# A change to a kernel

A Trainium2 kernel in Tile. Each change is traced through the code before it is run; then its result is given, and at the end why.

## The inputs

From the reference program:

~~~python
D_MODEL = 2048
BATCH = 1
SEQ = 256
DEPTH = 1
A_HEAD_DIM = 128
A_WIDTH = D_MODEL // 2
A_HEADS = A_WIDTH // A_HEAD_DIM
A_CHUNK = 64
B_HEAD_DIM = 128
B_WIDTH = D_MODEL // 2
B_HEADS = B_WIDTH // B_HEAD_DIM
Q_BLOCK = 128
D_FF = -(-(8 * D_MODEL) // (3 * 256)) * 256
N_IN = 4 * A_WIDTH + 3 * B_WIDTH + B_HEADS + 2 * D_MODEL
RMS_EPS = 1e-6
CHUNK = 64
N_META = 16
D_RWKV = 1024
RWKV_HEAD = 64
N_RWKV_HEADS = D_RWKV // RWKV_HEAD
D_DECAY_LORA = 64
D_AAA_LORA = 64
D_CONV = 1024
CONV_GROUP = 64
CONV_WIDTH = 3
LNX_EPS = 64e-5
RW_COLS = 4 * D_RWKV + D_DECAY_LORA + D_AAA_LORA
CV_COLS = 4 * D_CONV
IN_COLS = RW_COLS + CV_COLS
D_MIX = D_RWKV + D_CONV
_drawn_inputs = setup_inputs
def setup_inputs(seed=0):
    out = dict(first_inputs(seed))
    for name, value in second_inputs(seed + 1).items():
        if name != "x":
            out[name + "_2"] = value
    return out
def setup_inputs(seed=0):
    import zlib
    import numpy as np
    out = dict(_drawn_inputs(seed))
    spreads = {}
    factors = {'hgrn_norm_w': 4.455,
     'norm_mix_post': 2.983,
     'norm_ffn_pre': 3.057,
     'norm_ffn_post': 13.102,
     'w_lora_up_2': 5.448,
     'a0_2': 7.629,
     'k_k_2': 200.0,
     'k_a_2': 5.451,
     'lnx_g_2': 19.465,
     'lnx_b_2': 200.0,
     'b_fox_f': 5.033}
    for name, (base, spread) in spreads.items():
        noise = np.random.default_rng([zlib.crc32(name.encode()), seed]).standard_normal(out[name].shape)
        drawn = base * np.exp(spread * noise) if base else spread * noise
        out[name] = __import__('jax').numpy.asarray(drawn.astype(out[name].dtype))
    for name, factor in factors.items():
        out[name] = (out[name] * factor).astype(out[name].dtype)
    return out
~~~

## The kernel

This version passes the check below. Parts that the changes do not touch are left out, as marked.

~~~python
import math
from contextlib import ExitStack
import concourse.bass as bass
import concourse.tile as tile
from concourse import mybir
from concourse._compat import with_exitstack
from concourse.masks import make_identity
F32 = mybir.dt.float32
F32R = mybir.dt.float32r
U8 = mybir.dt.uint8
AF = mybir.ActivationFunctionType
ALU = mybir.AluOpType
AX = mybir.AxisListType
P = 128
D = 2048
S = 256
NM = 16
L = S + NM
KT = D // P
DFF = 5632
NH = 8
RMS_EPS = 1e-6
LNX_EPS = 64e-5
NEG = -1.0e30
WCH = 1024
# ... lines 26 to 29 left out
def bc_mid(ap, n):
    s = list(ap.shape)
    return ap.unsqueeze(1).to_broadcast([s[0], n] + s[1:])
# ... lines 33 to 41 left out
):
# ... lines 43 to 45 left out
    const = ctx.enter_context(tc.tile_pool(name="const", bufs=1))
    wpool = ctx.enter_context(tc.tile_pool(name="wpool", bufs=4))
# ... lines 48 to 50 left out
    dram = ctx.enter_context(tc.tile_pool(name="dram", bufs=1, space=bass.MemoryType.DRAM))
    def acc_bank():
        b = ps_acc.tile([P, 512], F32, name="acc")
        return b
    def mix_bank():
        b = ps_mix.tile([P, 512], F32, name="mx")
        return b
    queue = []
# ... lines 59 to 66 left out
    def pump(n):
        credit[0] = min(credit[0] + n, n)
        with ExitStack() as es:
# ... lines 70 to 72 left out
            while queue and credit[0] > 0.0:
                credit[0] -= step()
    def drain():
        while queue:
            step()
    rate = [0]
    behind = [None]
    mm_last = [None]
    def split(hi, lo, src, eng=dve):
        return (
            act.copy(hi, src),
            eng.tensor_tensor(lo, src, hi.bitcast(F32), ALU.subtract),
        )
    AHEAD = 3
    plan = []
    loaded = []
# ... lines 89 to 94 stand in the diff
            plan.append((w2, kts[k], min(ch, len(kts) - k), c0, ncol))
    def plan_cols(w2, c0, ncol, kts, width=512, ch=2):
        for c in range(c0, c0 + ncol, width):
            plan_super(w2, c, min(width, c0 + ncol - c), kts, ch)
    def load_chunk():
        w2, k0, nk, c0, ncol = plan[pos[0]]
        pos[0] += 1
        st = wpool.tile([P, WCH], F32, name="st", bufs=3)
        n = nk * ncol
        nc.sync.dma_start(
            st[:, :n].rearrange("p (k n) -> p k n", n=ncol),
            w2[k0 * P:(k0 + nk) * P, c0:c0 + ncol].rearrange("(k p) n -> p k n", p=P),
        )
        loaded.append((st[:, :n], ncol))
    def issue_chunk():
# ... lines 110 to 116 stand in the diff
            share = behind[0] is not None and queue and pos[0] % 3 == 0
            splits.append(split(wh, wl, st, pool if share else dve))
        ready.append(tuple(w.rearrange("p (k n) -> p k n", n=ncol) for w in (wh, wl)))
    def next_chunk(k0, c0, ncol):
        _, pk, nk, pc, pn = plan[pos[1]]
        assert (pk, pc, pn) == (k0, c0, ncol), (plan[pos[1]], k0, c0, ncol)
        pos[1] += 1
        while len(splits) < min(len(plan), pos[1] + AHEAD):
            issue_chunk()
        return nk, ready.pop(0)
    def feat_super(c0, ncol, nkt, hilo, n, evac):
        groups = [(m, min(P, ncol - m)) for m in range(0, ncol, P)]
        accs = [acc_bank() for _ in groups]
        k0 = 0
        while k0 < nkt:
            nk, (wh, wl) = next_chunk(k0, c0, ncol)
            ops = [hilo(k0 + k) for k in range(nk)]
            for i, ((m, mw), a) in enumerate(zip(groups, accs)):
                wide = 2 * n <= 512
                av = a[:mw, :2 * n].rearrange("p (a t) -> p a t", a=2) if wide else a[:mw, :n]
                for k in range(nk):
                    pair = ops[k]
                    first = k0 + k == 0
                    last = k0 + k == nkt - 1
                    if wide:
                        pe.matmul(av, wh[:, k, m:m + mw], pair, start=first, stop=False)
                        mm_last[0] = pe.matmul(
                            av[:, 1, :], wl[:, k, m:m + mw], pair[:, 0, :], start=False, stop=last
                        )
                    else:
                        pe.matmul(av, wh[:, k, m:m + mw], pair[:, 0, :], start=first, stop=False)
                        pe.matmul(av, wh[:, k, m:m + mw], pair[:, 1, :], start=False, stop=False)
                        mm_last[0] = pe.matmul(av, wl[:, k, m:m + mw], pair[:, 0, :], start=False, stop=last)
                if k0 + nk == nkt:
                    evac(i, av)
            k0 += nk
            pump(rate[0])
    def total(dst, ps):
        act.copy(dst, ps[:, 1, :])
        return dve.tensor_tensor(dst, ps[:, 0, :], dst, ALU.add)
# ... lines 157 to 181 stand in the diff
    ALL_KT = list(range(KT))
    plan_cols(w_in[0], 5120, 1024, ALL_KT)
    plan_cols(w_in[0], 4096, 1024, ALL_KT)
    plan_cols(w_in[0], 6144, 1032, ALL_KT, FC)
    for c in (1024, 0, 2048, 3072):
        plan_cols(w_in[0], c, 1024, ALL_KT)
    plan_cols(w_in[0], 9224, D, ALL_KT)
    plan_cols(w_in[0], 7176, D, ALL_KT)
    plan_cols(w_up_b[0], 0, D, ALL_KT[:8])
    plan_cols(w_up_a[0], 0, D, ALL_KT[:8])
    plan_cols(w_o[0], 0, D, ALL_KT)
# ... lines 193 to 199 stand in the diff
              1536, 512, 2560, 4736 + 1024, 4736 + 2048, 4736 + 3072, 4736):
        plan_super(w_in2[0], c, 512, ALL_KT)
    plan_cols(w_out[0], 0, D, OUT1_KT)
    plan_cols(w_out[0], 0, D, OUT2_KT)
    ident = const.tile([P, P], F32)
    make_identity(nc, ident)
    ones = const.tile([P, P], F32)
    dve.memset(ones, 1.0)
    eps_t = const.tile([P, 2], F32)
    dve.memset(eps_t[:, 0:1], RMS_EPS)
    dve.memset(eps_t[:, 1:2], LNX_EPS)
    eps_r = eps_t[:, 0:1]
    kpool = ctx.enter_context(tc.tile_pool(name="kpool", bufs=1, side="right"))
    mixers = ExitStack()
    cb1 = mixers.enter_context(tc.tile_pool(name="cb1", bufs=1, side="right"))
    tpool = mixers.enter_context(tc.tile_pool(name="tpool", bufs=1, side="right"))
    def T(i, dt=F32):
        t = tpool.tile([P, 2048], dt, name=f"t{i}")
        return t
    def T8(i, dt=F32):
        return T(i, dt).rearrange("p (k t) -> p k t", t=S)
# ... lines 221 to 223 left out
    scr = scr_stack.enter_context(tc.tile_pool(name="scr", bufs=2, side="right"))
    x2d = x[0]
# ... lines 226 to 228 left out
    rows = {}
# ... lines 230 to 233 left out
        rows[key] = (g, fill[g])
# ... lines 235 to 237 left out
    def pv(key, i, n=1):
        g, o = rows[key]
        return pcol[:, g, o + i:o + i + n]
# ... lines 241 to 246 left out
        for tb in range(2):
# ... lines 248 to 253 left out
    add_rows("ffn_post", r128(norm_ffn_post[0]), 0)
    add_rows("in_g", r128(norm_in_g[0]), 0)
# ... lines 256 to 259 left out
    load_x(512, 512)
    load_chunk()
    load_x(1024, 1024)
    pre_col = cb1.tile([P, 16], F32)
    b = mix_bank()
    pe.transpose(b[:, :16], pre_row, ident[:16, :16])
    hold.append(dve.tensor_copy(pre_col, b[:, :16]))
    def operand(n=S):
        t = apool.tile([P, KT, 2, n], F32R, name="opnd")
        return t
# ... lines 270 to 276 stand in the diff
            for tb in range(2):
                k = 2 * kp + j
                pe.transpose(
                    b[:, j * S + tb * P:j * S + (tb + 1) * P], xt[tb][:, k * P:(k + 1) * P], ident
                )
        bv = b.rearrange("p (k t) -> p k t", t=S)
# ... lines 283 to 289 stand in the diff
        issue_chunk()
    x_pairs = [2]
    def h_ops0(k):
        while x_pairs[0] < min(KT // 2, k // 2 + 3):
            x_pair(x_pairs[0])
            x_pairs[0] += 1
# ... lines 296 to 305 stand in the diff
        q = act.activation(dst, src, AF.Sqrt, scale=1.0 / D, bias=eps_r)
        dve.reciprocal(dst, dst)
        return q
    def spread(r2):
        dg_last[0] = dve.tensor_tensor(
            dg.rearrange("p (b t) -> p b t", t=P), bc_mid(ident, 2), bc(r2, P), ALU.mult
        )
        b = mix_bank()
        pe.matmul(b[:, :S], ones, dg, start=True, stop=True)
        return b[:, :S]
    def token_sums(b, parts):
        for tb in range(2):
            for i, t in enumerate(parts):
                pe.matmul(
                    b[:, tb:tb + 1], t[:, tb * P:(tb + 1) * P], ones[:, 0:1],
                    start=i == 0, stop=i == len(parts) - 1,
                )
    def row_scales():
        xsq = T(2)
        for tb in range(2):
            act.activation(xsq, xt[tb], AF.Square, accum_out=ssq[:, tb:tb + 1])
            yield
        inv_norm(rst, ssq)
# ... lines 329 to 339 stand in the diff
    add_rows("lb1", r128(hgrn_lb_logits[1]), 1)
    bfox = cb1.tile([P, NH], F32)
    nc.gpsimd.dma_start(bfox, b_fox_f[0].partition_broadcast(P))
    add_rows("mu", r128(mu_shift[0]), 1)
    add_rows("k_k", r128(k_k[0]), 1)
    add_rows("k_a", r128(k_a[0]), 1)
    add_rows("r_k", r_k[0].rearrange("(n a) b -> n (a b)", a=2), 1)
    add_rows("lnx_g", r128(lnx_g[0]), 1)
    add_rows("lnx_b", r128(lnx_b[0]), 1)
    for j in range(3):
        add_rows(f"conv{j}", r128(conv_w[0, j]), 1)
    cmask = cb1.tile([P, P], F32)
# ... lines 352 to 400 left out
    def params():
# ... lines 402 to 413 left out
        dve.tensor_scalar(lbt[:, 4, :], lbt[:, 3, :], -1.0, 1.0, ALU.mult, ALU.add)
        yield
    queue.append(params())
    def feat_section(c0, evac):
        for s in range(2):
            feat_super(c0 + 512 * s, 512, KT, h_ops0, S, lambda i, ps, s=s: evac(4 * s + i, ps))
    bk = T8(0)
    feat_section(5120, lambda j, ps: scaled(bk[:, j, :], ps, rr1))
    bq = T8(1)
    feat_section(4096, lambda j, ps: scaled(bq[:, j, :], ps, rr1))
    bv = T(2).rearrange("p (b n) -> p b n", n=1024)
    fz = cb1.tile([P, 5, 2, NH], F32)
    def ev_bv(s, tb, ps):
        n = min(FC, 1024 - FC * s)
        act.activation(bv[:, tb, FC * s:FC * s + n], ps[:, :n], AF.Copy, scale=rst[:, tb:tb + 1])
        if n < FC:
# ... lines 430 to 436 stand in the diff
    oa = T8(10)
    def pipeline(stages, n):
        for t in range(n + len(stages) - 1):
            for i in reversed(range(len(stages))):
                if 0 <= t - i < n:
                    stages[i](t - i)
                    yield
    exp_last = [None]
    def fox():
        dve.tensor_tensor(fz[:, 0], fz[:, 0], bc_mid(bfox, 2), ALU.add)
        act.activation(fz[:, 1], fz[:, 0], AF.Abs)
        act.activation(fz[:, 2], fz[:, 1], AF.Exp, scale=-1.0)
        act.activation(fz[:, 3], fz[:, 2], AF.Ln, bias=1.0)
        dve.tensor_scalar(fz[:, 4], fz[:, 0], 0.0, None, ALU.min)
        dve.tensor_tensor(fz[:, 4], fz[:, 4], fz[:, 3], ALU.subtract)
        yield
        b = mix_bank()
        for tb in range(2):
# ... lines 455 to 488 left out
        def turn(hd):
            lg = lgs.pop(hd)
            b = mix_bank()
            for j in range(3):
                pe.transpose(b[:, j * P:(j + 1) * P], lg[:, j * P:(j + 1) * P], ident)
            pt = pts[hd] = scr.tile([P, 3 * P], F32, name="pt", tag="pt")
            act.copy(pt, b[:, :3 * P])
# ... lines 496 to 527 left out
    hgrn_last = [None]
    def hgrn():
# ... lines 530 to 537 left out
        for g in range(2):
            hs = slice(4 * g, 4 * g + 4)
            bsc = None
            for lev in [128, 64, 32] + LEVELS:
# ... lines 542 to 549 left out
                lo = slice(0, lev)
                hi = slice(lev, 2 * lev) if lev == 128 else slice(lev - 1, 2 * lev)
# ... lines 552 to 605 left out
            for tb in range(2):
# ... lines 607 to 616 left out
                for h in range(4):
                    act.activation(on[:, h, :], b[:, h * P:(h + 1) * P], AF.Square, accum_out=st8[:, h:h + 1])
                hgrn_last[0] = act.activation(st8[:, 4:8], st8[:, 0:4], AF.Sqrt, scale=1.0 / P, bias=eps_r)
                dve.reciprocal(st8[:, 8:12], st8[:, 4:8])
                dve.tensor_tensor(on, b.rearrange("p (h n) -> p h n", n=P), bc(st8[:, 8:12], P), ALU.mult)
                yield
                b2 = mix_bank()
                for h in range(4):
                    pe.transpose(b2[:, h * P:(h + 1) * P], on[:, h, :], ident)
                ts = slice(tb * P, (tb + 1) * P)
                dve.scalar_tensor_tensor(
                    oa[:, hs, ts], b2.rearrange("p (h n) -> p h n", n=P), pv("hnw", 0),
                    ga_s[:, hs, ts], ALU.mult, ALU.mult,
                )
                yield
# ... lines 632 to 639 stand in the diff
    def ev_ag(j, ps):
        z = scr.tile([P, S], F32, name="z")
        scaled(z, ps, rr1)
# ... lines 643 to 849 stand in the diff
        b = mix_bank()
        for k in range(8):
            pe.transpose(b[:, k * NM:(k + 1) * NM], mrow[:, (8 * q + k) * P:(8 * q + k + 1) * P], ident[:NM, :NM])
        act.copy(mcol[:, 8 * q:8 * q + 8, :], b[:, :8 * NM].rearrange("p (k t) -> p k t", t=NM))
    msqt = msc[:, 1, :].rearrange("p (k t) -> p k t", t=NM)
    act.activation(msqt, mcol, AF.Square)
    mred = msc[:, 2, :NM]
    dve.tensor_reduce(mred, msqt.rearrange("p k t -> p t k"), AX.X, ALU.add)
    bm = mix_bank()
    pe.matmul(bm[:, :NM], ones, mred, start=True, stop=True)
# ... lines 860 to 869 stand in the diff
        n = L - t0
        if z is None:
            z = rw.tile([P, L], F32, name="z", bufs=2)
        dve.tensor_tensor(z[:, :n], ps, rr3[:, t0:], ALU.mult)
        om, mu = omu[:, mi:mi + 1], pv("mu", mi)
        if t0 == 0:
            act.activation(dst, z, AF.Copy, scale=om)
            dve.scalar_tensor_tensor(dst[:, 1:], z[:, :L - 1], mu, dst[:, 1:], ALU.mult, ALU.add)
        else:
            o = NM - t0
            act.activation(dst, z[:, o:n], AF.Copy, scale=om)
            dve.scalar_tensor_tensor(dst, z[:, o - 1:n - 1], mu, dst, ALU.mult, ALU.add)
    T14 = NM - 2
    def sec(c0, t0, evac):
        feat_super(c0, 512, KT, x_ops(t0), L - t0, evac)
    def k_proj(hf, ops, z):
        kT = kpool.tile([P, 4, L], F32, name="k")
        feat_super(1024 + 512 * hf, 512, KT, ops, L,
# ... lines 888 to 911 stand in the diff
    kT = k_proj(0, x_ops0, z_scr)
    drain()
    feat_super(4096, P, KT, x_ops(0), L, ev_lora)
    scr_stack.close()
    mixers.close()
    b2stack = ExitStack()
    mixpool = b2stack.enter_context(tc.tile_pool(name="mixpool", bufs=1, side="right"))
    mixt = mixpool.tile([P, KT, S], F32, name="mixt")
    rwstack = ExitStack()
    rw = rwstack.enter_context(tc.tile_pool(name="rw", bufs=1, side="right"))
    def r4(name, n=L, tag=""):
        t = rw.tile([P, 4, L], F32, name=name, tag=tag or name)
        return t[:, :, :n]
    def conv_half(hf):
# ... lines 926 to 966 left out
    def g_proj(hf):
        def ev(i, ps):
            g = rw.tile([P, S], F32, name="g", bufs=2)
            f = 4 * hf + i
            ev_shift(mixt[:, f, :], 24 + f, ps, T14)
            act.activation(g, mixt[:, f, :], AF.Sigmoid)
            pool.tensor_tensor(mixt[:, f, :], mixt[:, f, :], g, ALU.mult)
# ... lines 974 to 976 left out
    def rwkv(hf, kT, src):
# ... lines 978 to 1008 left out
        act.activation(tmp, tmp, AF.Exp, scale=-0.5)
        yield 0.6
        ein = r4("ein")
        act.activation(ein, sw, AF.Exp, scale=-EMH)
# ... lines 1013 to 1015 left out
        act.activation(sw, sw, AF.Exp, scale=EMH)
# ... lines 1017 to 1107 left out
        X = r4("X", tag="kk").rearrange("p a t -> p (a t)")[:72, :1024].rearrange("p (s t) -> p s t", t=32)
# ... lines 1109 to 1315 left out
        for _ in norm0:
# ... lines 1317 to 1352 left out
    for hf in range(2):
        if hf == 1:
            kT = k_proj(1, x_ops(0), lambda: None)
            drain()
        src = {}
# ... lines 1358 to 1368 left out
    def mix_ops(k):
        if k in (8, 9):
            ops = x0[:, k - 8]
        else:
            ops = mo[:, k]
        if k not in OUT1_KT:
            return ops
        while len(cut) < min(12, OUT1_KT.index(k) // 2 * 2 + 6):
            j = OUT1_KT[len(cut)]
            if j != 8:
                split_pair(mo[:, j:j + 2], mixt[:, j:j + 2, :])
            cut.extend((j, j + 1))
        return ops
    xt2 = [mixt[:, 8:12, :], mixt[:, 12:16, :], mixt[:, 0:4, :], rw.tile([P, 4, S], F32, name="x3", tag="u")]
    def x_cols(tb, s):
        return xt2[2 * tb + s // 2][:, 2 * (s % 2):2 * (s % 2) + 2, :].rearrange("p a t -> p (a t)")
    def ev_part(s, tb, ps):
        if s == 0 and tb == 0:
            for i in range(4):
# ... lines 1388 to 1394 stand in the diff
    nc.gpsimd.dma_start(gfr, norm_f_g.partition_broadcast(P))
    fs = rw.tile([P, 2, 8], F32, name="fs")
    def ev_out(s, tb, ps):
        xs = x_cols(tb, s)
        dve.tensor_tensor(xs, xs, ps, ALU.add)
        sqj = rw.tile([P, 512], F32, name="sqj", tag="s2", bufs=2)
        act.activation(sqj, xs, AF.Square, accum_out=fs[:, tb, s:s + 1])
        if s < 2 + tb:
            pool.tensor_tensor(xs, xs, gfr[:, 512 * s:512 * s + 512], ALU.mult)
    def finish_rows(tb):
        dve.tensor_reduce(fs[:, tb, 4:5], fs[:, tb, 0:4], AX.X, ALU.add)
        act.activation(fs[:, tb, 5:6], fs[:, tb, 4:5], AF.Sqrt, scale=1.0 / D, bias=eps_r)
        dve.reciprocal(fs[:, tb, 6:7], fs[:, tb, 5:6])
        rs = fs[:, tb, 6:7]
        for s in (0, 3, 1, 2):
            xs = x_cols(tb, s)
            if s >= 2 + tb:
                dve.scalar_tensor_tensor(xs, xs, rs, gfr[:, 512 * s:512 * s + 512], ALU.mult, ALU.mult)
            elif s == 1:
                act.activation(xs, xs, AF.Copy, scale=rs)
            else:
                dve.tensor_scalar(xs, xs, rs, None, ALU.mult)
        for hf in range(2):
            (nc.sync, nc.scalar)[hf].dma_start(
                out[0, tb * P:(tb + 1) * P, 1024 * hf:1024 * hf + 1024],
# ... lines 1420 to 1426 stand in the diff
            a = acc_bank()
            for k in OUT2_KT:
                if k % 2 == 0 and tb == 0:
                    chunks[s, k] = next_chunk(k, 512 * s, 512)[1]
                wh, wl = (w[:, k % 2, :] for w in chunks[s, k - k % 2])
                hi, lo = (mix_ops(k)[:, i, tb * P:(tb + 1) * P] for i in range(2))
                pe.matmul(a, hi, wh, start=k == OUT2_KT[0], stop=False)
                pe.matmul(a, lo, wh, start=False, stop=False)
                pe.matmul(a, hi, wl, start=False, stop=k == OUT2_KT[-1])
            ev_out(s, tb, a)
# ... lines 1437 to 1446 left out
_OUT_SHAPE = (1, S, D)
def kernel(**inputs):
# ... lines 1449 to 1453 left out
    for name in _INS:
        a = _np.ascontiguousarray(inputs[name])
        arrays[f"in_{name}_dram"] = a
        args.append(
            nc.dram_tensor(f"in_{name}_dram", a.shape, mybir.dt.from_np(a.dtype), kind="ExternalInput").ap()
        )
    args.append(nc.dram_tensor("out_0_dram", _OUT_SHAPE, F32, kind="ExternalOutput").ap())
# ... lines 1461 to 1464 left out
~~~

## The check

Each version is built for the chip and then run in the instruction-level simulator with its race detector on. The run must end, and the outputs must be finite and agree with the reference within bounds. A version can fail by a data race, a semaphore race, a deadlock, NaN or inf, wrong values, a read of memory that it has not written, or a refusal by the build. The simulator fills memory that was never written with NaN and refuses most reads of bytes that still belong to an earlier tile. Tile gives a tile its slot at its first write; tiles of one tag take their slots in the order in which the code first writes them, while other ready work may be reordered; a deadlock over slots is found when the kernel is built.

## Change 1, to the kernel above

~~~diff
--- before.py
+++ after.py
@@ -89,6 +89,7 @@
     ready = []
     splits = []
     hold = []
+    spare = []
     pos = [0, 0]
     def plan_super(w2, c0, ncol, kts, ch=2):
         for k in range(0, len(kts), ch):
@@ -110,7 +111,11 @@
         if not loaded:
             load_chunk()
         st, ncol = loaded.pop(0)
-        wh, wl = (wpool.tile([P, WCH], F32R, name=name)[:, :st.shape[1]] for name in ("wh", "wl"))
+        if spare:
+            t = T(spare.pop(0), F32R)
+            wh, wl = (t[:, i * WCH:i * WCH + st.shape[1]] for i in range(2))
+        else:
+            wh, wl = (wpool.tile([P, WCH], F32R, name=name)[:, :st.shape[1]] for name in ("wh", "wl"))
         with ExitStack() as es:
             while hold:
                 es.enter_context(tc.issue_after(hold.pop().ins))
@@ -157,25 +162,42 @@
     def scaled(dst, ps, row):
         total(dst, ps)
         dve.tensor_tensor(dst, dst, row, ALU.mult)
-    def tok_super(c0, kts, hilo, evac, ncol=512):
-        accs = [acc_bank()[:, :ncol] for _ in range(2)]
+    def tok_super(c0, kts, hilo, evac, ncol=512, head=0, tail=0, hook=None):
+        width = min(ncol, 512)
+        ch = 1024 // ncol if ncol > 512 else 2
+        keys = [(tb, h) for tb in range(2) for h in range(ncol // width)]
+        accs = {key: acc_bank()[:, :width] for key in keys}
         nkt = len(kts)
-        k0 = 0
-        while k0 < nkt:
-            nk, (wh, wl) = next_chunk(kts[k0], c0, ncol)
-            ops = [hilo(kts[k0 + k]) for k in range(nk)]
-            for tb, a in enumerate(accs):
-                for k in range(nk):
-                    hi, lo = (ops[k][:, i, tb * P:(tb + 1) * P] for i in range(2))
-                    first = k0 + k == 0
-                    last = k0 + k == nkt - 1
-                    pe.matmul(a, hi, wh[:, k, :], start=first, stop=False)
-                    pe.matmul(a, lo, wh[:, k, :], start=False, stop=False)
-                    pe.matmul(a, hi, wl[:, k, :], start=False, stop=last)
-            k0 += nk
+        n = -(-nkt // ch)
+        got = {}
+        def run(key, ci):
+            tb, h = key
+            if ci not in got:
+                got[ci] = next_chunk(kts[ci * ch], c0, ncol)
+            nk, (wh, wl) = got[ci]
+            a = accs[key]
+            for k in range(nk):
+                j = ci * ch + k
+                hi, lo = (hilo(kts[j], tb)[:, i, tb * P:(tb + 1) * P] for i in range(2))
+                wk, wm = (w[:, k, h * width:(h + 1) * width] for w in (wh, wl))
+                pe.matmul(a, hi, wk, start=j == 0, stop=False)
+                pe.matmul(a, lo, wk, start=False, stop=False)
+                mm_last[0] = pe.matmul(a, hi, wm, start=False, stop=j == nkt - 1)
+        for key in keys:
+            for ci in range(head):
+                run(key, ci)
+                if hook:
+                    hook("head", key, ci)
+        for ci in range(head, n - tail):
+            for key in keys:
+                run(key, ci)
             pump(rate[0])
-        for tb, a in enumerate(accs):
-            evac(tb, a)
+        for key in keys:
+            for ci in range(n - tail, n):
+                run(key, ci)
+                if hook:
+                    hook("tail", key, ci - n + tail)
+            evac(key[0], accs[key], key[1])
     FC = 344
     OUT1_KT = list(range(8, KT)) + list(range(4))
     OUT2_KT = list(range(4, 8))
@@ -193,7 +215,7 @@
     for c in range(0, DFF, 512):
         plan_super(w_ffn_in[0], c, 512, ALL_KT)
         plan_super(w_ffn_in[0], DFF + c, 512, ALL_KT)
-    plan_cols(w_ffn_down[0], 0, D, list(range(DFF // P)))
+    plan_cols(w_ffn_down[0], 0, D, list(range(DFF // P)), 1024, 1)
     plan_super(w_in2[0], 1024, 512, ALL_KT)
     plan_super(w_in2[0], 4096, P, ALL_KT, 8)
     for c in (0, 2048, 3072, 3584, 4224 + 1024, 4224 + 2048, 4224 + 3072, 4224,
@@ -270,7 +292,6 @@
     def split_pair(t, src):
         return split(t[:, :, 0, :], t[:, :, 1, :], src)
     ah = operand()
-    xT_sb = [T8(0), T8(1)]
     def x_pair(kp):
         b = mix_bank()
         for j in range(2):
@@ -283,7 +304,6 @@
         h = scr.tile([P, 2, S], F32, name="hq", tag="lg")
         dve.tensor_tensor(h, bv, bc(pre_col[:, 2 * kp:2 * kp + 2], S), ALU.mult)
         hold[:] = split_pair(ah[:, 2 * kp:2 * kp + 2], h)
-        act.copy(xT_sb[kp // 4][:, 2 * (kp % 4):2 * (kp % 4) + 2, :], bv)
     issue_chunk()
     for kp in range(2):
         x_pair(kp)
@@ -296,10 +316,11 @@
         return h_ops(k)
     def h_ops(k):
         return ah[:, k]
+    def h_tok(k, tb):
+        return ah[:, k]
     ssq = cb1.tile([P, 2], F32)
     rst = cb1.tile([P, 2], F32)
     rr1 = cb1.tile([P, S], F32, name="rr1")
-    xT_dram = dram.tile([2, P, 8, S], F32, name="xT_dram")
     dg = cb1.tile([P, S], F32)
     dg_last = [None]
     def inv_norm(dst, src):
@@ -329,11 +350,6 @@
         for _ in range(2):
             yield
         act.copy(rr1, spread(rst))
-        while x_pairs[0] < KT // 2:
-            yield
-        for i in range(2):
-            nc.scalar.dma_start(xT_dram[i], xT_sb[i])
-        yield
     queue.append(row_scales())
     rate[0] = 1
     add_rows("lb0", r128(hgrn_lb_logits[0]), 1)
@@ -430,7 +446,7 @@
             act.activation(fz[:, 0, tb, :], ps[:, n:], AF.Copy, scale=rst[:, tb:tb + 1])
     for s in range(3):
         tok_super(
-            6144 + FC * s, list(range(KT)), h_ops, lambda tb, ps, s=s: ev_bv(s, tb, ps), ncol=FC
+            6144 + FC * s, ALL_KT, h_tok, lambda tb, ps, h, s=s: ev_bv(s, tb, ps), ncol=FC
         )
     crep = T8(8)
     ob = T8(9)
@@ -632,8 +648,8 @@
     queue.append(hgrn())
     for s in range(2):
         tok_super(
-            2048 + 512 * s, list(range(KT)), h_ops,
-            lambda tb, ps, s=s: act.activation(
+            2048 + 512 * s, ALL_KT, h_tok,
+            lambda tb, ps, h, s=s: act.activation(
                 va[:, tb, 512 * s:512 * s + 512], ps, AF.Copy, scale=rst[:, tb:tb + 1]
             ),
         )
@@ -643,207 +659,204 @@
         act.activation(ga_s[:, j, :], z, AF.Sigmoid)
         pool.tensor_tensor(ga_s[:, j, :], ga_s[:, j, :], z, ALU.mult)
     feat_section(3072, ev_ag)
-    def gate_tiles(i0, i1, c0):
-        t = [T8(i0), T8(i1)]
-        for s in range(4):
-            feat_super(
-                c0 + 512 * s, 512, KT, h_ops, S,
-                lambda i, ps, s=s: scaled(t[s // 2][:, (4 * s + i) % 8, :], ps, rr1),
-            )
-        return t
-    gb_t = gate_tiles(0, 1, 9224)
+    def cols(s, n=512):
+        return slice(n * s, n * s + n)
+    gb_t = [T(0), T(1)]
+    for s in range(4):
+        tok_super(
+            9224 + 512 * s, ALL_KT, h_tok,
+            lambda tb, ps, h, s=s: act.activation(gb_t[tb][:, cols(s)], ps, AF.Copy, scale=rst[:, tb:tb + 1]),
+        )
     up = {}
     def pre_b():
         up["b"] = [T4(3), T4(5)]
         for q in range(4):
             ks = slice(2 * q, 2 * q + 2)
             split_pair(up["b"][q // 2][:, 2 * (q % 2):2 * (q % 2) + 2], ob[:, ks, :])
+            yield
+            g = gb_t[q // 2][:, cols(q % 2, 1024)]
             with tc.issue_after(hgrn_last[0].ins):
-                act.activation(gb_t[0][:, ks, :], gb_t[0][:, ks, :], AF.Sigmoid)
-            yield
-            with tc.issue_after(hgrn_last[0].ins):
-                act.activation(gb_t[1][:, ks, :], gb_t[1][:, ks, :], AF.Sigmoid)
+                act.activation(g, g, AF.Sigmoid)
             yield
     drain()
     queue.append(pre_b())
-    ga_t = gate_tiles(2, 8, 7176)
+    ga_t = [T(2), T(8)]
+    def ev_ga(s, tb, ps):
+        with tc.issue_after(hgrn_last[0].ins):
+            act.activation(ga_t[tb][:, cols(s)], ps, AF.Sigmoid, scale=rst[:, tb:tb + 1])
+    for s in range(4):
+        tok_super(7176 + 512 * s, ALL_KT, h_tok, lambda tb, ps, h, s=s: ev_ga(s, tb, ps))
     drain()
-    def ev_up(tiles, j, ps):
-        t = tiles[j // 8][:, j % 8, :]
-        y = scr.tile([P, S], F32, name="z")
-        total(y, ps)
-        dve.tensor_tensor(t, t, y, ALU.mult)
     def pre_a():
         for q in range(4):
             ks = slice(2 * q, 2 * q + 2)
             split_pair(up["a"][q // 2][:, 2 * (q % 2):2 * (q % 2) + 2], oa[:, ks, :])
-            act.activation(ga_t[0][:, ks, :], ga_t[0][:, ks, :], AF.Sigmoid)
             yield
-            act.activation(ga_t[1][:, ks, :], ga_t[1][:, ks, :], AF.Sigmoid)
-            yield
-    def up_section(key, evac):
-        t = up[key]
-        for s in range(4):
-            feat_super(512 * s, 512, 8, lambda k: t[k // 4][:, k % 4], S,
-                       lambda i, ps, s=s: evac(4 * s + i, ps))
+    def up_ops(key):
+        return lambda k, tb: up[key][k // 4][:, k % 4]
     up_a = operand()
     up["a"] = [up_a[:, 0:4], up_a[:, 4:8]]
     queue.append(pre_a())
-    up_section("b", lambda j, ps: ev_up(gb_t, j, ps))
+    def ev_ub(s, tb, ps):
+        g = gb_t[tb][:, cols(s)]
+        dve.tensor_tensor(g, g, ps, ALU.mult)
+    for s in range(4):
+        tok_super(512 * s, ALL_KT[:8], up_ops("b"), lambda tb, ps, h, s=s: ev_ub(s, tb, ps))
     drain()
     scr_stack.close()
     scr = scr_stack.enter_context(tc.tile_pool(name="scr2", bufs=2, side="right"))
     mg = [T4(i) for i in (3, 4, 5, 6)]
-    res = [T8(7), T8(9)]
-    for i in range(2):
-        nc.scalar.dma_start(res[i], xT_dram[i])
-    def ev_merge(j, ps):
-        t = ga_t[j // 8][:, j % 8, :]
-        y = scr.tile([P, S], F32, name="y", tag="sq", bufs=4)
-        total(y, ps)
-        dve.tensor_tensor(t, t, y, ALU.mult)
-        pool.tensor_tensor(t, t, gb_t[j // 8][:, j % 8, :], ALU.add)
-        split_pair(mg[j // 4][:, j % 4:j % 4 + 1], t.unsqueeze(1))
-    up_section("a", ev_merge)
-    def boundary(y_tiles, wkey, nkey, sxx_in, opnd, col0, rnext, sxx_out):
-        acc = scr.tile([P, S], F32, name="sacc", bufs=1)
-        last = []
-        late = []
-        def tile_of(tiles, j, n=1):
-            return tiles[j // 8][:, j % 8:j % 8 + n, :]
-        def products(j):
-            y, r = tile_of(y_tiles, j)[:, 0], tile_of(res, j)[:, 0]
-            t = acc2 if j == 0 else scr.tile([P, 2, S], F32, name="sq2", bufs=2)
-            dve.tensor_tensor(t[:, 1, :], y, r, ALU.mult)
-            act.activation(t[:, 0, :], y, AF.Square)
-            if j > 0:
-                pool.tensor_tensor(acc2, acc2, t, ALU.add)
-        def sums(t, first, final):
-            for tb in range(2):
-                pe.matmul(
-                    last[tb][:, 0:1], t[:, tb * P:(tb + 1) * P], ones[:, 0:1], start=first, stop=final
-                )
-        def ev(j, ps):
-            sq = acc if j == 0 else scr.tile([P, S], F32, name="sq", bufs=4)
-            y = tile_of(y_tiles, j)[:, 0]
-            total(y, ps)
-            q = act.activation(sq, y, AF.Square)
-            if j == 0:
+    xr = [T(7), T(9)]
+    for tb in range(2):
+        nc.scalar.dma_start(xr[tb], x2d[tb * P:(tb + 1) * P, :])
+    def row_of(vec):
+        t = T(10)
+        nc.gpsimd.dma_start(t, vec.partition_broadcast(P))
+        return t
+    wrow = row_of(norm_mix_post[0])
+    def turn4(src):
+        b = mix_bank()
+        for i in range(4):
+            pe.transpose(b[:, i * P:(i + 1) * P], src[:, i * P:(i + 1) * P], ident)
+        return b.rearrange("p (k t) -> p k t", t=P)
+    def tok(tb, c0=0):
+        return slice(c0 + tb * P, c0 + tb * P + P)
+    def ev_merge(s, tb, ps):
+        t = ga_t[tb][:, cols(s)]
+        dve.tensor_tensor(t, t, ps, ALU.mult)
+        pool.tensor_tensor(t, t, gb_t[tb][:, cols(s)], ALU.add)
+        queue.append(turn_merged(s, tb))
+    def turn_merged(s, tb):
+        b = turn4(ga_t[tb][:, cols(s)])
+        split(mg[s][:, :, 0, tok(tb)], mg[s][:, :, 1, tok(tb)], b)
+        yield
+    for s in range(4):
+        tok_super(512 * s, ALL_KT[:8], up_ops("a"), lambda tb, ps, h, s=s: ev_merge(s, tb, ps))
+    def norm_join(yw, wrow, gkey, opnd, col0, sxx_in, sxx_out):
+        sy = cb1.tile([P, 2, 6], F32, name="sy")
+        sq = cb1.tile([P, 2, 8], F32, name="sq")
+        rt = cb1.tile([P, 2], F32, name="rt")
+        def ev(tb, i, ps):
+            j = scr.tile([P, 512], F32, name="junk", bufs=2)
+            q = act.activation(j, ps, AF.Square, accum_out=sy[:, tb, i:i + 1])
+            if i == 0 and tb == 0:
                 with tc.issue_after(q.ins):
                     act.preload_act_table(AF.Sqrt)
-            if j >= KT - 4:
-                if not late:
-                    last.extend((mix_bank(), mix_bank()))
-                    sums(acc, True, False)
-                else:
-                    sums(late[-1][2], False, False)
-                late.append((j, y, sq))
-                return
-            act.activation(y, y, AF.Copy, scale=pv(wkey, j))
-            queue.append(gather(j, sq))
-        def gather(j, sq):
-            products(j)
-            if j > 0:
-                pool.tensor_tensor(acc, acc, sq, ALU.add)
-            yield
-        rows = {}
-        def finish():
-            sums(late[-1][2], False, True)
-            for tb in range(2):
-                q = act.activation(
-                    rt[:, tb:tb + 1], last[tb][:, 0:1], AF.Sqrt, scale=1.0 / D, bias=eps_r
-                )
-            dve.reciprocal(rt, rt)
-            rows["ps"] = spread(rt)
-            hold[:] = [q, dg_last[0]]
-            for j, y, _ in late:
-                dve.tensor_scalar(y, y, pv(wkey, j), None, ALU.mult)
-            rows["sb"] = scr.tile([P, S], F32, name="rr", bufs=1)
-            queue.append(next_scale())
-        def merge(k0, n, eng, row):
-            y, r = tile_of(y_tiles, k0, n), tile_of(res, k0, n)
-            dve.tensor_tensor(y, y, bc_mid(row, n), ALU.mult)
-            eng.tensor_tensor(r, r, y, ALU.add)
-            for i in range(n):
-                w = pv(nkey, k0 + i)
-                h, l_ = (opnd[:, k0 + i, a, col0:col0 + S] for a in range(2))
-                act.activation(h, r[:, i, :], AF.Copy, scale=w)
-                dve.scalar_tensor_tensor(l_, r[:, i, :], w, h.bitcast(F32), ALU.mult, ALU.subtract)
-        done = [0]
-        def ops(k):
-            while done[0] < min(KT, k + 6 - k % 2):
-                k0 = done[0]
-                if k0 == 0:
-                    merge(0, 1, dve, rows["ps"])
-                    merge(1, 1, dve, rows["ps"])
-                    act.copy(rows["sb"], rows["ps"])
-                else:
-                    merge(k0, 2, dve if k0 < 4 else pool, rows["sb"])
-                    if k0 == 4:
-                        for j in range(KT - 4, KT):
-                            products(j)
-                done[0] += 2
-            return opnd[:, k]
-        def next_scale():
-            b = mix_bank()
-            with tc.issue_after(mm_last[0].ins):
-                for i in range(2):
-                    token_sums(b[:, 2 * i:2 * i + 2], [acc2[:, i, :]])
-            dve.tensor_tensor(sxx_out, rt, b[:, 0:2], ALU.mult)
-            dve.scalar_tensor_tensor(sxx_out, b[:, 2:4], 2.0, sxx_out, ALU.mult, ALU.add)
+            if i == 3:
+                act.activation(rt[:, tb:tb + 1], sy[:, tb, 3:4], AF.Sqrt, scale=1.0 / D, bias=sy[:, tb, 5:6])
+                y = dve.tensor_tensor(yw(tb, 3), ps, wrow[:, cols(3)], ALU.mult)
+                r = dve.reciprocal(rt[:, tb:tb + 1], rt[:, tb:tb + 1])
+                return r
+            dve.tensor_tensor(yw(tb, i), ps, wrow[:, cols(i)], ALU.mult)
+            products(tb, i)
+            if i == 2:
+                dve.tensor_reduce(sy[:, tb, 4:5], sy[:, tb, 0:3], AX.X, ALU.add)
+                dve.tensor_scalar(sy[:, tb, 5:6], sy[:, tb, 4:5], 1.0 / D, RMS_EPS, ALU.mult, ALU.add)
+        def products(tb, i):
+            j = scr.tile([P, 512], F32, name="junk", bufs=2)
+            act.activation(j, yw(tb, i), AF.Square, accum_out=sq[:, tb, i:i + 1])
+            j = scr.tile([P, 512], F32, name="junk2", bufs=1)
+            dve.scalar_tensor_tensor(
+                j, yw(tb, i), 1.0, xr[tb][:, cols(i)], ALU.mult, ALU.mult, accum_out=sq[:, tb, 4 + i:5 + i]
+            )
+        joined = [0, 0]
+        turned = [0, 0]
+        def join(tb):
+            c = joined[tb]
+            joined[tb] += 1
+            if c == 3:
+                products(tb, 3)
+            x_ = xr[tb][:, cols(c)]
+            return dve.scalar_tensor_tensor(x_, yw(tb, c), rt[:, tb:tb + 1], x_, ALU.mult, ALU.add)
+        def turn(tb):
+            c = turned[tb]
+            turned[tb] += 1
+            if joined[tb] <= c:
+                join(tb)
+            b = turn4(xr[tb][:, cols(c)])
+            for i in range(4):
+                k = 4 * c + i
+                hi, lo = (opnd[:, k, a, tok(tb, col0)] for a in range(2))
+                act.activation(hi, b[:, i, :], AF.Copy, scale=pv(gkey, k))
+                dve.scalar_tensor_tensor(lo, b[:, i, :], pv(gkey, k), hi.bitcast(F32), ALU.mult, ALU.subtract)
+        def need(k, tb, ahead=2):
+            while turned[tb] <= min(3, (k + ahead) // 4):
+                turn(tb)
+        def sums():
+            while min(turned) < 4:
+                yield
+            tot = scr.tile([P, 2, 2], F32, name="tot", bufs=1)
+            dve.tensor_reduce(tot[:, 0, :], sq[:, :, 0:4], AX.X, ALU.add)
+            dve.tensor_reduce(tot[:, 1, :], sq[:, :, 4:8], AX.X, ALU.add)
+            dve.tensor_tensor(sxx_out, rt, tot[:, 0, :], ALU.mult)
+            dve.scalar_tensor_tensor(sxx_out, tot[:, 1, :], 2.0, sxx_out, ALU.mult, ALU.add)
             dve.tensor_tensor(sxx_out, sxx_out, rt, ALU.mult)
             dve.tensor_tensor(sxx_out, sxx_out, sxx_in, ALU.add)
-            inv_norm(rt, sxx_out)
             yield
-            act.copy(rnext, spread(rt))
-            yield
-        return ev, finish, ops, done
-    rr2 = cb1.tile([P, S], F32, name="rr2", tag="rr1")
+        return ev, join, turn, need, sums
     ssq1 = cb1.tile([P, 2], F32)
     ssq2 = cb1.tile([P, 2], F32)
-    rt = cb1.tile([P, 2], F32)
-    acc2 = cb1.tile([P, 2, S], F32)
-    yt = [T8(0), T8(1)]
+    rst2 = cb1.tile([P, 2], F32)
+    rst3 = cb1.tile([P, 2], F32)
     fo = operand()
-    ev, fin, f_ops, _ = boundary(yt, "mix_post", "ffn_pre", ssq, fo, 0, rr2, ssq1)
+    y_t = [T(0), T(1)]
+    ev, join, turn, need, sums = norm_join(
+        lambda tb, i: y_t[tb][:, cols(i)], wrow, "ffn_pre", fo, 0, ssq, ssq1
+    )
+    def ev_o(s, tb, ps):
+        ev(tb, s, ps)
+        if s == 3:
+            for _ in range(2):
+                join(tb)
+    def early(what, key, ci):
+        if what == "tail" and key[0] == 1 and ci == 1:
+            turn(0)
+        if what == "head" and key[0] == 0 and ci == 1:
+            turn(1)
     for s in range(4):
-        feat_super(512 * s, 512, KT, lambda k: mg[k // 4][:, k % 4], S,
-                   lambda i, ps, s=s: ev(4 * s + i, ps))
-    fin()
-    hid = [T8(i) for i in (3, 4, 5, 6, 8, 10)]
+        if s == 3:
+            spare[:] = [2, 8]
+        tok_super(
+            512 * s, ALL_KT, lambda k, tb: mg[k // 4][:, k % 4], lambda tb, ps, h, s=s: ev_o(s, tb, ps),
+            tail=3 if s == 3 else 0, hook=early,
+        )
+    def scale2():
+        yield from sums()
+        inv_norm(rst2, ssq1)
+        yield
+    hid = {}
+    def hid_at(k):
+        if k // 8 not in hid:
+            hid[k // 8] = T8((3, 4, 5, 6, 2, 8)[k // 8])
+        return hid[k // 8][:, k % 8]
+    def f_ops(k, tb):
+        need(k, tb)
+        return fo[:, k]
+    def turn_hid(s, tb, t):
+        b = turn4(t)
+        k = 4 * s
+        hid_at(k)
+        act.copy(hid[k // 8][:, k % 8:k % 8 + 4, tok(tb)], b)
+        yield
     for s in range(DFF // 512):
-        sg = scr.tile([P, 4, S], F32, name="sg", tag="sg", bufs=1)
-        def ev_gate(i, ps):
-            scaled(sg[:, i, :], ps, rr2)
-            act.activation(sg[:, i, :], sg[:, i, :], AF.Silu)
-            pool.tensor_tensor(sg[:, i, :], sg[:, i, :], rr2, ALU.mult)
-        def ev_hid(i, ps):
-            j = 4 * s + i
-            h = hid[j // 8][:, j % 8, :]
-            total(h, ps)
-            dve.tensor_tensor(h, h, sg[:, i, :], ALU.mult)
-        feat_super(512 * s, 512, KT, f_ops, S, ev_gate)
-        feat_super(DFF + 512 * s, 512, KT, f_ops, S, ev_hid)
-    hq = []
-    hpos = [0, 0]
-    HN = DFF // P // 2
-    def hid_ops(k):
-        if k % 2 == 0:
-            while hpos[0] < min(4 * HN, hpos[1] + 3):
-                c = hpos[0] % HN
-                hh = scr.tile([P, 2, 2, S], F32R, name="hh", bufs=3)
-                split_pair(hh, hid[c // 4][:, 2 * (c % 4):2 * (c % 4) + 2, :])
-                hq.append(hh)
-                hpos[0] += 1
-            hpos[1] += 1
-            hq[:] = hq[-3:] if len(hq) > 3 else hq
-        return hq[max(0, len(hq) - 1 - (hpos[0] - hpos[1]))][:, k % 2]
+        sg = {}
+        def ev_gate(tb, ps, h):
+            sg[tb] = scr.tile([P, 512], F32, name="sg")
+            act.activation(sg[tb], ps, AF.Silu, scale=rst2[:, tb:tb + 1])
+        def ev_hid(tb, ps, h):
+            t = scr.tile([P, 512], F32, name="ht")
+            dve.scalar_tensor_tensor(t, ps, rst2[:, tb:tb + 1], sg[tb], ALU.mult, ALU.mult)
+            queue.append(turn_hid(s, tb, t))
+        if s == 0:
+            queue.append(scale2())
+        tok_super(512 * s, ALL_KT, f_ops, ev_gate, head=3 if s == 0 else 0, hook=early)
+        if s == 0:
+            drain()
+        tok_super(DFF + 512 * s, ALL_KT, f_ops, ev_hid)
     xo = operand(L)
     rr3 = const.tile([P, L], F32)
-    yt = [T8(0), T8(1)]
-    ev, fin, x_ops0, merged = boundary(yt, "ffn_post", "in_g", ssq1, xo, NM, rr3[:, NM:], ssq2)
-    mrow = T(2)[:NM, :]
-    msc = scr.tile([P, 4, S], F32, name="msc", tag="sg", bufs=1)
+    mrow = T(0)[:NM, :]
+    msc = scr.tile([P, 4, S], F32, name="msc", tag="hh", bufs=3)
     mcol = msc[:, 0, :].rearrange("p (k t) -> p k t", t=NM)
     nc.scalar.dma_start(mrow, meta_tokens)
     for q in range(2):
@@ -860,10 +873,49 @@
     inv_norm(rr3[:, :NM], bm[:, :NM])
     dve.tensor_tensor(mcol, mcol, bc(pv("in_g", 0, KT), NM), ALU.mult)
     split_pair(xo[:, :, :, :NM], mcol)
-    for s in range(4):
-        feat_super(512 * s, 512, DFF // P, hid_ops, S,
-                   lambda i, ps, s=s: ev(4 * s + i, ps))
-    fin()
+    HN = DFF // P // 2
+    hq = {}
+    hpos = [0]
+    def hid_ops(k, tb, s):
+        p = HN * s + k // 2
+        while hpos[0] < min(2 * HN, p + 2):
+            c = hpos[0] % HN
+            hq[hpos[0]] = scr.tile([P, 2, 2, S], F32R, name="hh", bufs=3)
+            hid_at(2 * c)
+            split_pair(hq[hpos[0]], hid[c // 4][:, 2 * (c % 4):2 * (c % 4) + 2, :])
+            hpos[0] += 1
+        return hq[p][:, k % 2]
+    drain()
+    wrow = row_of(norm_ffn_post[0])
+    yd = [T(0), T(1)]
+    ev, join, turn, need, sums = norm_join(
+        lambda tb, i: yd[i // 2].rearrange("p (b n) -> p b n", n=1024)[:, tb, cols(i % 2)],
+        wrow, "in_g", xo, NM, ssq1, ssq2,
+    )
+    def ev_down(s, tb, ps, h):
+        ev(tb, 2 * s + h, ps)
+        if s == 1 and h == 1:
+            for _ in range(2):
+                join(tb)
+    def early_down(what, key, ci):
+        if key == (1, 1) and ci == 0:
+            turn(0)
+    for s in range(2):
+        tok_super(
+            1024 * s, list(range(DFF // P)), lambda k, tb, s=s: hid_ops(k, tb, s),
+            lambda tb, ps, h, s=s: ev_down(s, tb, ps, h), ncol=1024, tail=2 if s == 1 else 0, hook=early_down,
+        )
+    def scale3():
+        yield from sums()
+        inv_norm(rst3, ssq2)
+        yield
+        act.copy(rr3[:, NM:], spread(rst3))
+        yield
+    def x_ops0(k):
+        for tb in range(2):
+            need(k, tb)
+        return xo[:, k]
+    queue.append(scale3())
     def x_ops(t0):
         return lambda k: xo[:, k, :, t0:]
     def ev_shift(dst, mi, ps, t0, z=None):
@@ -888,24 +940,14 @@
                    lambda i, ps: ev_shift(kT[:, i, :], 8 + 4 * hf + i, ps, 0, z()))
         return kT
     x2_dram = dram.tile([2, 2, P, 1024], F32, name="x2tok")
-    def turn_residual():
+    def keep_residual():
         for hf in range(2):
-            while merged[0] < 8 * hf + 8:
-                yield 2.0
             for tb in range(2):
-                xs = T(3 + tb)[:, 1024 * hf:1024 * hf + 1024].rearrange("p (q n) -> p q n", q=2)
-                for q in range(2):
-                    b = mix_bank()
-                    for i in range(4):
-                        pe.transpose(
-                            b[:, i * P:(i + 1) * P], res[hf][:, 4 * q + i, tb * P:(tb + 1) * P], ident
-                        )
-                    act.copy(xs[:, q, :], b)
-                    yield
-                nc.scalar.dma_start(x2_dram[tb, hf], xs.rearrange("p q n -> p (q n)"))
-    queue.append(turn_residual())
+                nc.scalar.dma_start(x2_dram[tb, hf], xr[tb][:, 1024 * hf:1024 * hf + 1024])
+        yield
+    queue.append(keep_residual())
     lt = kpool.tile([P, L], F32, name="lt")
-    z_scr = lambda: scr.tile([P, L], F32, name="z", tag="sq2", bufs=2)
+    z_scr = lambda: scr.tile([P, L], F32, name="z", tag="junk", bufs=2)
     def ev_lora(i, ps):
         ev_shift(lt, 32, ps, 0, z_scr())
         act.activation(lt[0:64, :], lt[0:64, :], AF.Tanh)
@@ -1388,7 +1430,7 @@
                 nc.scalar.dma_start(xt2[i].rearrange("p a t -> p (a t)"), x2_dram[i // 2, i % 2])
         dve.tensor_tensor(x_cols(tb, s), x_cols(tb, s), ps, ALU.add)
     for s in range(4):
-        tok_super(512 * s, OUT1_KT, mix_ops, lambda tb, ps, s=s: ev_part(s, tb, ps))
+        tok_super(512 * s, OUT1_KT, lambda k, tb: mix_ops(k), lambda tb, ps, h, s=s: ev_part(s, tb, ps))
     drain()
     split_pair(mo[:, 4:8], mixt[:, 4:8, :])
     gfr = rw.tile([P, D], F32, name="gfr", tag="AR")
@@ -1420,7 +1462,7 @@
                 xt2[2 * tb + hf].rearrange("p a t -> p (a t)"),
             )
     for s in range(2):
-        tok_super(512 * s, OUT2_KT, mix_ops, lambda tb, ps, s=s: ev_out(s, tb, ps))
+        tok_super(512 * s, OUT2_KT, lambda k, tb: mix_ops(k), lambda tb, ps, h, s=s: ev_out(s, tb, ps))
     chunks = {}
     for tb in range(2):
         for s in range(2, 4):
~~~

### Trace

1. Hunks in order.
 - `spare`: `issue_chunk` may take a weight pair from `T(i, F32R)`.
 - `tok_super`: several keys, `head`/`tail`/`hook`, up to four acc banks.
 - `plan_cols(w_ffn_down, ..., 1024, 1)`: one-k chunks, 1024 wide.
 - `xT_sb`, `xT_dram` and the end of `row_scales` go; `h_tok` comes.
 - Gates and up sections become token-major in T(0), T(1), T(2), T(8); `turn_merged` fills `mg`.
 - `boundary` becomes `norm_join`: `xr` in T(7), T(9); `wrow` in T(10); `sy`, `sq`, `rt` in `cb1`; tags `junk`, `junk2`, `tot`, `sg`, `ht`, `hh`.
 - FFN: `rst2` by `scale2`, lazy `hid`, `turn_hid`.
 - Down: `hid_ops`, `scale3` writing `rr3[:, NM:]`, `x_ops0`.
 - `keep_residual` replaces `turn_residual`; `z_scr` uses tag `junk`; the output sections get new lambdas.

2. Spare pairs. `spare = [2, 8]` is set at s == 3 of w_o, when local chunks 0 to 2 are already split, so chunks 3 and 4 take T(2) and T(8). Do these still hold `ga_t`? Its last readers are `turn_merged(3, tb)`, queued before w_o; section s = 0 of w_o alone pumps eight times. A pair needs 2 x 1024 = 2048 elements, the tile exactly. `hid` takes T(2) and T(8) only at k = 32, s = 8, long after.

3. Can the tail deadlock over `wh`, bufs 4? In the w_o tail, chunks 5, 6, 7 stay live while three more are issued. Wpool order is 0, 1, 2, 5, 6, 7, 8, 9, 10; chunk 9 needs the slot of 5, freed by `run((1, 0), 5)`. That run needs only chunk 5 and `mg`, nothing from chunk 9, so no cycle forms. The FFN head is alike: chunk 4 waits on key 1's chunk 0, which needs `turn(1)`, independent of later chunks. Down holds chunks 42 and 43 plus three ahead, five against four, again without a cycle.

4. Down shapes. `ch = 1024 // 1024 = 1` matches the plan, and n = 1 x 1024 = WCH. Keys give 2 x 2 = 4 banks of 512, as many as `feat_super` opens. `hid_ops`: p = 22*s + k//2; at k = 43, s = 1, p = 43 and hpos stops at 44. The prefetch keeps two `hh` tiles current out of three.

5. The sums. x + rt*yw has square sum `sxx_in` + 2 rt Σ(yw x) + rt² Σ(yw)², which `sums` forms. Is `xr` changed before its product? `products` for 0..2 is in `ev`, before any `join`; `join` at c == 3 calls `products(tb, 3)` first. Whether `accum_out` of `scalar_tensor_tensor` sums, the Trainium skill does not say.

6. Tile reuse. T(10) is `oa` until `pre_a`, drained before `row_of`. T(9) is `ob`, split in the drained `pre_b`. `mrow` in T(0) follows `y_t`, fully joined by FFN s = 0. `yd` follows `mrow`. Scr2 stays small: junk 4, junk2 2, sg 4, ht 4, hh 12 KiB = 26, against the old sacc 1, sq2 4, sq 4, rr 1, sg 4, hh 12 = 26, and `acc2` left `cb1`.

7. Operands. `turn_merged` and `turn` read one PSUM source on VectorE with an SBUF second; `ev_merge` and `ev_ub` take one PSUM input each. The PSUM page's limit of one PSUM tensor input per VectorE instruction holds.

8. Is `rst2` written before `ev_gate` reads it? `scale2` is queued before the first gate section, with pumps after body chunks 3 to 7. `need` reaches `turned = 4` at k = 10, (10+2)//4 = 3, chunk 5. Pump after 5: `sums` computes and yields. Pump after 6: `inv_norm(rst2, ssq1)`. Evacuation follows the last pump, so the write comes first.

9. The same for `rr3[:, NM:]`. The consumer is `k_proj(0, x_ops0, z_scr)` through `feat_super`, eight chunks; `ev_shift` with t0 = 0 reads `rr3[:, t0:]`, all 272 columns. `feat_super` evacuates inside the chunk where `k0 + nk == nkt`, before `pump(rate[0])`. So only the pumps after chunks 0 to 6 precede it.

10. Run it, with `rate[0] = 1` as last printed and a plain yield costing one.
 - Queue: `scale3`, then `keep_residual`; `drain()` before down left nothing else, and down queues nothing.
 - Chunk 4 (k = 8, 9): (9+2)//4 = 2, turned = 3; pumps 0 to 4 yield inside `while min(turned) < 4`.
 - Chunk 5 (k = 10, 11): turned = [4, 4]. Its pump runs the body of `sums` and stops at that generator's final `yield`.
 - Pump after chunk 6: `inv_norm(rst3, ssq2)`, then `yield`.
 - Chunk 7: matmuls, then `evac` four times reading `rr3`. `act.copy(rr3[:, NM:], spread(rst3))` needs a third resume, only after chunk 7.
 The early `turn(0)` in `early_down` does not help, since token block 1 also reaches 4 only at chunk 5.

11. Does anything else write `rr3[:, NM:]` first? `inv_norm(rr3[:, :NM], bm[:, :NM])` writes only the first 16 columns. The old `next_scale` had two steps and no wait for turned rows, so its copy came after chunk 1. Tile draws dependencies in program order, so a read traced before the write gets no edge to wait for it. The bodies of `step` and of lines 352 to 400 are left out; a yield cost far enough below one or a high enough rate would rescue this.

12. Remaining places. If the queue is served in order, `keep_residual` runs after `scale3`, when `xr` is fully joined. The output lambdas call `mix_ops` more often, but its `cut` loop does nothing the second time.

13. Weighing: slots, shapes and the norm algebra hold. The printed lines leave one fault: `ev_shift` multiplies by columns 16 to 271 of `rr3` one pump before their writer is emitted, on every schedule. Those bytes were never written and would be NaN in the simulator; the forecast is a read of unwritten memory, with NaN as its visible form.

Verdict before the run: it reads memory that it has not written, or goes out of bounds (chance of passing: 30 in 100).

### Result

The version read memory that it had not written, or went out of bounds.

~~~text
RuntimeError: Attempt to read data for sbuf tensor rr3_9807 (id: 1502) accessed memory that's partially uninitialized
~~~

## Trying a fix

Step 10 found this: the message's `rr3_9807` is `rr3`, partially uninitialized because its columns from `NM` on are read by `ev_shift` before `scale3` fills them. A repair must run that copy before chunk 7 evacuates; `drain()` at `k == KT - 2` does so without counting pumps.

~~~diff
--- before.py
+++ after.py
@@ -915,4 +915,6 @@
         for tb in range(2):
             need(k, tb)
+        if k == KT - 2:
+            drain()
         return xo[:, k]
     queue.append(scale3())
~~~

At k = 14 both entries of `turned` are already 4, so `drain()` cannot spin in `sums`; it emits the copy into `rr3` before the last chunk's evacuations. It also emits `keep_residual`, whose `xr` rows are all joined by then. The risk is a left-out `step` that serves the queue in turn, which would let `keep_residual` store early, or a later fault in values that this read hid. Slots and space do not change, so a pass is likelier than not. Chance of passing: 77 in 100.

The patched version passed the check.

The pass confirms that the copy into `rr3` now comes before the reads of the last chunk. It also speaks against a `step` that serves the queue in turn, since `keep_residual` would then have stored `xr` before its last joins; the body of `step` is left out, so this is inferred. The patched version was not run on a chip. The patch cures the order and gives up the pacing: all that is left in the queue, `keep_residual` included, is emitted before the matmuls of chunk 7. Dropping the `yield` behind `inv_norm(rst3, ssq2)` is another place to mend, if each pump makes one step.

## Why change 1 failed

A tile's reader waits only for a writer that was traced before it, so the queued writer of a scale row has to be emitted before the evacuation that reads it. The rule comes from the code's tracing order and the result. Before the change `next_scale` waited for no turned rows and reached its copy in its second step, well ahead of chunk 7. On a chip the failing order would scale `z` by whatever those SBUF bytes held.

The trace in hindsight. The forecast was right. Steps 9 and 10 decided it: reader in chunk 7 before its pump, writer needing a third resume. The result settles the doubt in step 11 over the yield cost and `rate[0]`, left-out code, only so far as that the read did come first.

Step 2 is inexact in giving k = 32, s = 8 for both spare tiles: `hid_at` takes T(2) there, but T(8) only at k = 40, s = 10; the conclusion stands. Step 13 expected NaN as the visible form, but the simulator raised an error at the read. Step 11's "so its copy came after chunk 1" rests on one step per pump, with the body of `step` left out.

Step 5's `accum_out` doubt is settled only as far as the patched version's agreement with the reference in the simulator.

To carry over. When a generator-driven queue emits the writer of a tile, count the resumes that it needs against the pumps left before the first reader is traced. If the generator waits in a loop, start the count from the chunk that releases it.
